# Attention half of the mixer's output projection moved to split float32r products, with new overlaid weight and activation buffers

A Trainium2 kernel in raw Bass, reviewed for correctness before it was run.

## The reference

~~~python
import math
import jax, jax.numpy as jnp
from jax import lax
import numpy as np
D_MODEL = 1024
BATCH = 1
SEQ = 256
DEPTH = 2
D_MIX = D_MODEL
D_ATTN = D_MIX // 2
D_CONV = D_MIX - D_ATTN
N_HEADS = 4
QK_NOPE = 128
QK_ROPE = 64
V_HEAD = D_ATTN // N_HEADS
Q_LORA = 256
KV_LORA = 128
CONV_WIDTH = 3
D_IN = Q_LORA + KV_LORA + QK_ROPE + 3 * D_CONV
ROPE_BASE = 10000.0
Q_BLOCK = 128
D_FF = 2816
N_EXPERTS = 8
TOP_K = 2
D_FF_EXPERT = 3584
N_DENSE = (DEPTH + 1) // 2
N_MOE = DEPTH // 2
RMS_EPS = 1e-6
LN_EPS = 1e-5
DEEPNORM_ALPHA = (2 * DEPTH) ** 0.25
DEEPNORM_BETA = (8 * DEPTH) ** -0.25
ADA_INIT_SCALE = 0.1
kernel_name = "hybrid_mla_shortconv_moe_deepnorm_adaln"
def rms_norm(x, g):
    xf = x.astype(jnp.float32)
    y = xf * lax.rsqrt(jnp.mean(xf * xf, axis=-1, keepdims=True) + RMS_EPS)
    return (y * g.astype(jnp.float32)).astype(x.dtype)
def layer_norm(x, g, b):
    xf = x.astype(jnp.float32)
    mu = jnp.mean(xf, axis=-1, keepdims=True)
    var = jnp.mean(jnp.square(xf - mu), axis=-1, keepdims=True)
    y = (xf - mu) * lax.rsqrt(var + LN_EPS) * g.astype(jnp.float32) + b.astype(jnp.float32)
    return y.astype(x.dtype)
def rope_angles(positions):
    inv_freq = ROPE_BASE ** (-jnp.arange(0, QK_ROPE, 2, dtype=jnp.float32) / QK_ROPE)
    ang = positions.astype(jnp.float32)[..., None] * inv_freq
    return jnp.cos(ang), jnp.sin(ang)
def apply_rope(x, cos, sin):
    half = x.shape[-1] // 2
    x1 = x[..., :half].astype(jnp.float32)
    x2 = x[..., half:].astype(jnp.float32)
    y = jnp.concatenate([x1 * cos - x2 * sin, x2 * cos + x1 * sin], axis=-1)
    return y.astype(x.dtype)
def causal_mla_attention(q_nope, q_rope, k_nope, k_rope, v):
    b, s, h, _ = q_nope.shape
    nb = s // Q_BLOCK
    scale = (QK_NOPE + QK_ROPE) ** -0.5
    qn = q_nope.reshape(b, nb, Q_BLOCK, h, QK_NOPE).transpose(1, 0, 2, 3, 4)
    qr = q_rope.reshape(b, nb, Q_BLOCK, h, QK_ROPE).transpose(1, 0, 2, 3, 4)
    key_pos = jnp.arange(s)
    def one_block(args):
        qn_b, qr_b, i = args
        sc = (jnp.einsum('bqhd,bkhd->bhqk', qn_b, k_nope)
              + jnp.einsum('bqhr,bkr->bhqk', qr_b, k_rope)).astype(jnp.float32) * scale
        q_pos = i * Q_BLOCK + jnp.arange(Q_BLOCK)
        mask = key_pos[None, :] <= q_pos[:, None]
        sc = jnp.where(mask[None, None], sc, jnp.finfo(jnp.float32).min)
        p = jax.nn.softmax(sc, axis=-1).astype(v.dtype)
        return jnp.einsum('bhqk,bkhd->bqhd', p, v)
    out = lax.map(one_block, (qn, qr, jnp.arange(nb)))
    return out.transpose(1, 0, 2, 3, 4).reshape(b, s, h * V_HEAD)
def causal_short_conv(u, w):
    s = u.shape[1]
    up = jnp.pad(u, ((0, 0), (CONV_WIDTH - 1, 0), (0, 0)))
    return sum(w[j] * up[:, j:j + s] for j in range(CONV_WIDTH))
def hybrid_mixer(h, cos, sin, w_in, q_norm_g, kv_norm_g, w_uq, w_ukv, conv_w, mix_norm_g, w_o):
    b, s, _ = h.shape
    z = h @ w_in
    o1 = Q_LORA
    o2 = o1 + KV_LORA
    o3 = o2 + QK_ROPE
    o4 = o3 + D_CONV
    o5 = o4 + D_CONV
    c_q, c_kv, k_rope = z[..., :o1], z[..., o1:o2], z[..., o2:o3]
    gate_b, gate_c, u = z[..., o3:o4], z[..., o4:o5], z[..., o5:]
    q = (rms_norm(c_q, q_norm_g) @ w_uq).reshape(b, s, N_HEADS, QK_NOPE + QK_ROPE)
    kv = (rms_norm(c_kv, kv_norm_g) @ w_ukv).reshape(b, s, N_HEADS, QK_NOPE + V_HEAD)
    q_nope, q_rope = q[..., :QK_NOPE], q[..., QK_NOPE:]
    k_nope, v = kv[..., :QK_NOPE], kv[..., QK_NOPE:]
    q_rope = apply_rope(q_rope, cos[:, :, None, :], sin[:, :, None, :])
    k_rope = apply_rope(k_rope, cos, sin)
    attn = causal_mla_attention(q_nope, q_rope, k_nope, k_rope, v)
    conv = gate_b * causal_short_conv(gate_c * u, conv_w)
    y = jnp.concatenate([rms_norm(attn, mix_norm_g[:D_ATTN]),
                         rms_norm(conv, mix_norm_g[D_ATTN:])], axis=-1)
    return y @ w_o
def swiglu(h, wg, wu, wd):
    return (jax.nn.silu(h @ wg) * (h @ wu)) @ wd
def top2_moe(h, router_w, router_b, wg, wu, wd):
    b, s, d = h.shape
    t = h.reshape(b * s, d)
    logits = (t @ router_w).astype(jnp.float32) + router_b.astype(jnp.float32)
    top_v, top_i = lax.top_k(logits, TOP_K)
    gates = jax.nn.softmax(top_v, axis=-1)
    combine = jnp.sum(jax.nn.one_hot(top_i, N_EXPERTS, dtype=jnp.float32) * gates[..., None], axis=1)
    combine = combine.astype(h.dtype)
    out = jnp.zeros_like(t)
    for e in range(N_EXPERTS):
        out = out + combine[:, e:e + 1] * swiglu(t, wg[e], wu[e], wd[e])
    return out.reshape(b, s, d)
def setup_inputs(seed: int = 0) -> dict:
    key = jax.random.key(seed)
    ks = iter(jax.random.split(key, 32))
    nrm = lambda shape, std: jax.random.normal(next(ks), shape, jnp.float32) * std
    gain = lambda shape: 1.0 + nrm(shape, 0.01)
    L = DEPTH
    x = nrm((BATCH, SEQ, D_MODEL), 1.0)
    c = nrm((BATCH, D_MODEL), 1.0)
    positions = (jnp.arange(SEQ, dtype=jnp.int32)[None, :]
                 + jax.random.randint(next(ks), (BATCH, 1), 0, 1024, dtype=jnp.int32))
    b_ada = nrm((L, 6, D_MODEL), 0.01)
    b_ada = b_ada.at[:, 2].add(1.0).at[:, 5].add(1.0).reshape(L, 6 * D_MODEL)
    return {
        "x": x,
        "c": c,
        "positions": positions,
        "w_in": nrm((L, D_MODEL, D_IN), D_MODEL ** -0.5),
        "q_norm_g": gain((L, Q_LORA)),
        "kv_norm_g": gain((L, KV_LORA)),
        "w_uq": nrm((L, Q_LORA, N_HEADS * (QK_NOPE + QK_ROPE)), Q_LORA ** -0.5),
        "w_ukv": nrm((L, KV_LORA, N_HEADS * (QK_NOPE + V_HEAD)), KV_LORA ** -0.5),
        "conv_w": nrm((L, CONV_WIDTH, D_CONV), CONV_WIDTH ** -0.5),
        "mix_norm_g": gain((L, D_MIX)),
        "w_o": nrm((L, D_MIX, D_MODEL), D_MIX ** -0.5 * DEEPNORM_BETA),
        "w_ada": nrm((L, D_MODEL, 6 * D_MODEL), D_MODEL ** -0.5 * ADA_INIT_SCALE),
        "b_ada": b_ada,
        "ln1_g": gain((L, D_MODEL)),
        "ln1_b": nrm((L, D_MODEL), 0.01),
        "ln2_g": gain((L, D_MODEL)),
        "ln2_b": nrm((L, D_MODEL), 0.01),
        "ffn_w_gate": nrm((N_DENSE, D_MODEL, D_FF), D_MODEL ** -0.5),
        "ffn_w_up": nrm((N_DENSE, D_MODEL, D_FF), D_MODEL ** -0.5),
        "ffn_w_down": nrm((N_DENSE, D_FF, D_MODEL), D_FF ** -0.5 * DEEPNORM_BETA),
        "moe_router_w": nrm((N_MOE, D_MODEL, N_EXPERTS), D_MODEL ** -0.5),
        "moe_router_b": nrm((N_MOE, N_EXPERTS), 0.01),
        "moe_w_gate": nrm((N_MOE, N_EXPERTS, D_MODEL, D_FF_EXPERT), D_MODEL ** -0.5),
        "moe_w_up": nrm((N_MOE, N_EXPERTS, D_MODEL, D_FF_EXPERT), D_MODEL ** -0.5),
        "moe_w_down": nrm((N_MOE, N_EXPERTS, D_FF_EXPERT, D_MODEL), D_FF_EXPERT ** -0.5 * DEEPNORM_BETA),
    }
def reference(x, c, positions, w_in, q_norm_g, kv_norm_g, w_uq, w_ukv, conv_w, mix_norm_g, w_o,
              w_ada, b_ada, ln1_g, ln1_b, ln2_g, ln2_b, ffn_w_gate, ffn_w_up, ffn_w_down,
              moe_router_w, moe_router_b, moe_w_gate, moe_w_up, moe_w_down):
    cos, sin = rope_angles(positions)
    c_act = jax.nn.silu(c)
    for l in range(DEPTH):
        mod = (c_act @ w_ada[l] + b_ada[l])[:, None, :]
        shift1, scale1, gate1, shift2, scale2, gate2 = jnp.split(mod, 6, axis=-1)
        h = x * (1 + scale1) + shift1
        y = hybrid_mixer(h, cos, sin, w_in[l], q_norm_g[l], kv_norm_g[l], w_uq[l], w_ukv[l],
                         conv_w[l], mix_norm_g[l], w_o[l])
        x = layer_norm(DEEPNORM_ALPHA * x + gate1 * y, ln1_g[l], ln1_b[l])
        h = x * (1 + scale2) + shift2
        if l % 2 == 0:
            i = l // 2
            f = swiglu(h, ffn_w_gate[i], ffn_w_up[i], ffn_w_down[i])
        else:
            i = l // 2
            f = top2_moe(h, moe_router_w[i], moe_router_b[i], moe_w_gate[i], moe_w_up[i], moe_w_down[i])
        x = layer_norm(DEEPNORM_ALPHA * x + gate2 * f, ln2_g[l], ln2_b[l])
    return x
_drawn_inputs = setup_inputs
def setup_inputs(seed=0):
    import zlib
    import numpy as np
    out = dict(_drawn_inputs(seed))
    spreads = {}
    factors = {'q_norm_g': 6.894,
     'kv_norm_g': 8.0,
     'mix_norm_g': 8.0,
     'ln1_g': 2.713,
     'ln2_g': 3.415,
     'moe_router_b': 31.567,
     'ln2_b': 2.863}
    for name, (base, spread) in spreads.items():
        noise = np.random.default_rng([zlib.crc32(name.encode()), seed]).standard_normal(out[name].shape)
        drawn = base * np.exp(spread * noise) if base else spread * noise
        out[name] = __import__('jax').numpy.asarray(drawn.astype(out[name].dtype))
    for name, factor in factors.items():
        out[name] = (out[name] * factor).astype(out[name].dtype)
    return out
~~~

## The kernel before

This version passed the check below.

Parts that the change does not touch are left out, as marked.

~~~python
from contextlib import ExitStack
import numpy as np
import concourse.bass as bass
from concourse import mybir
F32 = mybir.dt.float32
F32R = mybir.dt.float32r
I32 = mybir.dt.int32
ALU = mybir.AluOpType
ACT = mybir.ActivationFunctionType
AX_X = mybir.AxisListType.X
P = 128
D = 1024
KC = D // P
T = 256
TT = T // P
L = 2
HEADS, NOPE, ROPE, VH = 4, 128, 64, 128
HALF = ROPE // 2
Q_LORA, KV_LORA = 256, 128
ZA = Q_LORA + KV_LORA + ROPE
D_CONV = 512
CC = D_CONV // P
FF = 2816
FF_STEPS = FF // 256
E = 8
FE = 3584
E_STEPS = FE // 512
OVER = 3
ITEMS = E + OVER
SCALE = float(NOPE + ROPE) ** -0.5
ALPHA = float((2 * L) ** 0.25)
RMS_EPS, LN_EPS = 1e-6, 1e-5
MASKED = -1e30
ROPE_BASE = 10000.0
TWO_PI = 2.0 * np.pi
RING = 7
SLOT = 4096
RING_PAD = 224
HALF_PAD = 128
MIX_PAD = 40
UNIT = 1024
SRING = 4
HEAD = 4
SCATTER_BANKS = ((5, 6), (7, 2))
GATE_BANKS = (0, 7)
FF_UNITS = 6 * (FF_STEPS - 1) + 2
E_UNITS = 12 * E_STEPS
E_LOADS = 3 * E_STEPS
SMALL = (("q_norm_g", Q_LORA // P), ("kv_norm_g", KV_LORA // P), ("mix_norm_g", KC), ("conv_w", 3 * CC),
         ("ln1_g", KC), ("ln1_b", KC), ("ln2_g", KC), ("ln2_b", KC))
PRM_AT = {name: L * sum(rows for _, rows in SMALL[:n]) for n, (name, _) in enumerate(SMALL)}
PRM = L * sum(rows for _, rows in SMALL)
PRM_LOADS = len(SMALL)
VECS = 6
GATES = (2, 5)
BANK7 = [("ada", 0, 0, 0), "params", ("ada", 0, 1, 0)]
PE_ROWS = (1, 2, 3)
# ... lines 58 to 61 left out
ADA_ORDER = [("ada", l, n) for l in range(L) for n in range(2 * VECS)]
FF_ADA = [("ada", 0, 10), ("ada", 0, 11)] + [("ada", 1, n) for n in range(FF_STEPS - 2)]
EARLY = 4
MIX_UNITS = 12
MRING = 3
MIX_ADA = (((5, 6), (7,), (8, 9)), ((), (9, 10), (11,)))
# ... lines 68 to 80 left out
def trunk(nc, a, out):
    with ExitStack() as ctx:
        def sb(name, shape, dt=F32, stack=ctx):
            return stack.enter_context(nc.sbuf_tensor(name, shape, dt))
        sems = {}
        def sem(name):
            sems[name] = ctx.enter_context(nc.semaphore(name))
            return sems[name]
        ps = ctx.enter_context(nc.psum_tensor("ps", [P, 8, 512], F32))
        sb("ring_pad", [P, RING_PAD])
        ring = ExitStack()
        raw = [sb(f"raw{k}", [P, SLOT], stack=ring) for k in range(RING)]
        ring.close()
        low = [sb(f"low{k}", [P, SLOT], F32R) for k in range(RING)]
        x_sb = sb("x_sb", [P, TT, D])
        yv = sb("yv", [P, TT, D])
        h_t = sb("h_t", [P, KC, T])
        ln_g = sb("ln_g", [P, D])
        ln_b = sb("ln_b", [P, D])
        gate1 = sb("gate1", [P, D])
        front = ExitStack()
        gate2 = sb("gate2", [P, D], stack=front)
        front.close()
        hx_hi0 = sb("hx_hi0", [P, KC // 2, T], F32R)
        ada_acc = sb("ada_acc", [P, 2, D])
        ada_bias = sb("ada_bias", [P, D])
        att_tmp = sb("att_tmp", [P, D], stack=front)
        front.close()
        hx_hi1 = sb("hx_hi1", [P, KC // 2, T], F32R)
        hx_lo0 = sb("hx_lo0", [P, KC // 2, T], F32R)
        ident = sb("ident", [P, P])
        c_col = sb("c_col", [P, KC])
# ... lines 113 to 171 left out
        xn_rows = nc.dram_tensor("xn_rows", [T, D], F32, kind="Internal").ap()
        sb("mix_pad", [P, MIX_PAD])
        mix = ExitStack()
        zn = sb("zn", [P, TT, Q_LORA + KV_LORA], stack=mix)
        kr = sb("kr", [P, TT, 2, 2, ROPE], stack=mix)
        cq_t = sb("cq_t", [P, 2, T], stack=mix)
        ckv_t = sb("ckv_t", [P, T], stack=mix)
        kr_t = sb("kr_t", [P, 2, T], stack=mix)
        qr = sb("qr", [P, TT, HEADS, ROPE], stack=mix)
        qr_t = sb("qr_t", [P, 2, T], stack=mix)
        late = ExitStack()
        qn_t = sb("qn_t", [P, HEADS, T], stack=late)
        kn_t = sb("kn_t", [P, HEADS, T], stack=late)
        v_sb = sb("v_sb", [P, TT, HEADS * VH], stack=late)
        late.close()
        w_mix = sb("w_mix", [P, MRING, UNIT], F32R, mix)
        gb_t = sb("gb_t", [P, CC, T], stack=mix)
        gc_t = sb("gc_t", [P, CC, T], stack=mix)
        cv = sb("cv", [P, CC, T], stack=late)
        late.close()
        hx_lo1 = sb("hx_lo1", [P, KC // 2, T], F32R, mix)
        cu = sb("cu", [P, CC, T + 2], stack=mix)
        mix.close()
        hx_hi, hx_lo = (hx_hi0, hx_hi1), (hx_lo0, hx_lo1)
        rp_k = cu[:, 0, 2:].rearrange("p (k t r) -> p k t r", k=4, t=TT)
        rp_q = cv[:, :, :].rearrange("p k (t h r) -> p k t h r", t=TT, h=HEADS)
        p0 = zn[:, :, :].rearrange("p t n -> p (t n)")[:, 0:HEADS * P].rearrange("p (h s) -> p h s", h=HEADS)
        p1, cv_t, a_t = gb_t, gc_t, cv
        p_t0, p_t1 = qn_t, kn_t[:, :, 0:P]
        sq = h_t[:, 0:CC, :]
        ff = ExitStack()
        sb("half_pad", [P, HALF_PAD], stack=ff)
        w_hi = sb("w_hi", [P, SRING, UNIT], F32R, ff)
        h_hi = sb("h_hi", [P, KC, T], F32R, ff)
        h_lo = sb("h_lo", [P, KC, T], F32R, ff)
        sil = sb("sil", [P, 512], stack=ff)
        hid_hi = sb("hid_hi", [P, 512], F32R, ff)
        hid_lo = sb("hid_lo", [P, 512], F32R, ff)
        hid = h_t[:, 4:8, P:T]
        sel = h_t[:, 0:2, P:T]
        sel_t = h_lo[:, 0:2, P:T]
        y_hi = (h_hi[:, 0:4, P:T], h_hi[:, 4:8, P:T])
        y_lo = (hid_hi, hid_lo)
# ... lines 215 to 234 left out
        hx_hi_ready, hx_lo_ready = sem("hx_hi_ready"), sem("hx_lo_ready")
        mix_hi, mix_lo, mix_used = sem("mix_hi"), sem("mix_lo"), sem("mix_used")
        gb_ready, gc_ready, cu_ready = sem("gb_ready"), sem("gc_ready"), sem("cu_ready")
        ssq_ready, rms_ready, zn_ready = sem("ssq_ready"), sem("rms_ready"), sem("zn_ready")
        znt_mm, znt_ready = sem("znt_mm"), sem("znt_ready")
        qn_mm, kn_mm, qr_mm, v_mm = sem("qn_mm"), sem("kn_mm"), sem("qr_mm"), sem("v_mm")
        qn_ready, kn_ready, qr_ready, v_ready = (sem("qn_ready"), sem("kn_ready"), sem("qr_ready"),
                                                 sem("v_ready"))
        qrt_mm, qrt_ready = sem("qrt_mm"), sem("qrt_ready")
        score_mm, max_ready, exp_ready, prob_ready = (sem("score_mm"), sem("max_ready"), sem("exp_ready"),
                                                      sem("prob_ready"))
        pt_mm, pt_ready = sem("pt_mm"), sem("pt_ready")
        conv_ready, conv_sq, conv_scaled = sem("conv_ready"), sem("conv_sq"), sem("conv_scaled")
        gstd_ready, grr_ready = sem("gstd_ready"), sem("grr_ready")
        yc_mm, yc_ready = sem("yc_mm"), sem("yc_ready")
        attn_mm, attn_sq, attn_scaled, ya_mm = sem("attn_mm"), sem("attn_sq"), sem("attn_scaled"), sem("ya_mm")
        var_ready, std_ready = sem("var_ready"), sem("std_ready")
        silu_done, hid_done = sem("silu_done"), sem("hid_done")
        hidt_mm, hid_hi_ready, hid_lo_ready = sem("hidt_mm"), sem("hid_hi_ready"), sem("hid_lo_ready")
        logit_mm, rel_ready, expo_ready, chosen_ready = (sem("logit_mm"), sem("rel_ready"), sem("expo_ready"),
                                                         sem("chosen_ready"))
        place_mm, plan_ready = sem("place_mm"), sem("plan_ready")
        sel_ready, token_mm, selt_ready = sem("sel_ready"), sem("token_mm"), sem("selt_ready")
        rows_stored, row_ready, slot_rows_full = sem("rows_stored"), sem("row_ready"), sem("slot_rows_full")
        xg_mm, xg_ready, xg_hi_ready, xg_lo_ready = (sem("xg_mm"), sem("xg_ready"), sem("xg_hi_ready"),
                                                     sem("xg_lo_ready"))
        y_ready, y_lo_ready, scatter_mm, acc_ready = (sem("y_ready"), sem("y_lo_ready"), sem("scatter_mm"),
                                                      sem("acc_ready"))
        ff_mm, ff0_mm = sem("ff_mm"), sem("ff0_mm")
        res_added, z_ready = sem("res_added"), sem("z_ready")
        xg2_ready, xg2_hi = sem("xg2_ready"), sem("xg2_hi")
# ... lines 266 to 322 left out
        L0 = len(loads)
        def slot_of(name):
            return raw[place_of[name]][:, :]
        def low_of(name):
            return low[place_of[name]][:, :]
        def wait_load(eng, name):
# ... lines 329 to 342 left out
        XT_BANK = ((0, 2), (2, 5), (0, 2), (0, 2))
        ACT_C, DVE_C = (0, 1, 2, 3), (4, 5, 6, 7)
# ... lines 345 to 352 left out
        def bank7(use):
            return BANK7.index(use)
        def prm_col(l, name, k=0, n=1):
            base = PRM_AT[name] + l * dict(SMALL)[name] + k
            return prm[:, base:base + n]
        block = ctx.enter_context(nc.Block())
        @block.sync
        def _(sp):
            sp.dma_start(c_col[:, :], a["c"].rearrange("a (k p) -> p (a k)", p=P),
                         allow_slow_non_contiguous=True).then_inc(c_loaded, 16)
            for n, (name, parts, _) in enumerate(loads):
# ... lines 364 to 366 left out
                for lo, hi, chunks, src in parts:
                    dst = raw[n % RING][:, lo:hi].rearrange("p (c n) -> p c n", c=chunks)
                    sp.dma_start(dst, src).then_inc(half_full[n] if n < EARLY and lo == 0 else slot_full[n % RING], 16)
                if name == ("ada", 0, 3):
                    for t in range(TT):
# ... lines 372 to 436 left out
        def _(act):
# ... lines 438 to 442 left out
            def ada_init(k):
                if k >= 2:
                    act.wait_ge(bank7_full, bank7(("ada", (k - 2) // VECS, (k - 2) % VECS,
                                                   1 if (k - 2) % VECS in GATES else 0)) + 1)
                act.activation(ada_acc[:, k % 2, :], ada_bias[:, :], ACT.Copy, scale=ident[:, k:k + 1]).then_inc(ada_set, 1)
            def drain_ada(l, vec, part=0):
                use = bank7(("ada", l, vec, part))
                act.wait_ge(bank7_full, use + 1)
                if vec in GATES:
                    act.activation((gate1 if vec == 2 else gate2)[:, part * 512:(part + 1) * 512], ps[:, 7, :],
                                   ACT.Copy).then_inc(bank7_free, 1)
                else:
                    row = {0: 0, 1: 1, 3: 2, 4: 3}[vec]
                    one = vec in (1, 4)
                    act.activation(modc[:, l, row, :], ps[:, 7, 0:KC], ACT.Identity,
                                   bias=ones[:, 0:1] if one else eps[:, 2:3]).then_inc(bank7_free, 1)
                k = l * VECS + vec
                if part == (1 if vec in GATES else 0) and k + 2 < L * VECS:
                    ada_init(k + 2)
            def modulate(v, l, row, last, t):
# ... lines 463 to 469 left out
                for c in range(KC) if v >= 1 and t == 0 else ACT_C:
                    act.wait_ge(xt_mm, TT * KC * v + KC * t + (c | 3) + 1)
                    act.activation(h_t[:, c, tok], ps[:, XT_BANK[v][t] + c // 4, (c % 4) * P:(c % 4 + 1) * P], ACT.Identity,
                                   scale=scale[:, c:c + 1], bias=shift[:, c:c + 1]).then_inc(ht_ready, 1)
            def layer_std(k, t):
                act.wait_ge(var_ready, TT * k + t + 1)
# ... lines 476 to 497 left out
            drain_ada(0, 0)
            act.wait_ge(bank7_full, bank7("params") + 1)
            act.activation(prm[:, :], ps[:, 7, 0:PRM], ACT.Copy).then_inc(bank7_free, 1)
            drain_ada(0, 1)
            def mixer(l):
# ... lines 503 to 510 left out
                def unit(n):
# ... lines 512 to 514 left out
                    if n >= MRING:
                        act.wait_ge(mix_used, g - MRING + 1)
                    act.activation(w_mix[:, n % MRING, :], slot_of(name)[:, at:at + UNIT], ACT.Copy).then_inc(mix_hi, 1)
                def halve(b):
                    if b == 0:
                        act.wait_ge(ht_ready, HT[2 * l] + (8 if l == 0 else 12))
                    else:
                        act.wait_ge(ht2_ready, HT2[2 * l] + (8 if l == 0 else 4))
                    act.activation(hx_hi[b][:, :, :], h_t[:, 4 * b:4 * b + 4, :], ACT.Copy).then_inc(hx_hi_ready, 1)
                halve(0)
                unit(0)
# ... lines 526 to 538 left out
                act.activation(rms[:, 0, :], ssq[:, 0, :], ACT.Sqrt, scale=1.0 / Q_LORA, bias=eps[:, 0:1])
                act.activation(rms[:, 1, :], ssq[:, 1, :], ACT.Sqrt, scale=1.0 / KV_LORA, bias=eps[:, 0:1]).then_inc(rms_ready, 1)
                for n in range(3, 6):
                    unit(n)
                act.wait_ge(mix_used, MIX_UNITS * l + 4)
                act.activation(gb_t[:, :, :].rearrange("p c t -> p (c t)"), ps[:, 0:2, :].rearrange("p b n -> p (b n)"),
                               ACT.Copy).then_inc(gb_ready, 1)
                for n in range(6, 9):
                    unit(n)
                act.wait_ge(mix_used, MIX_UNITS * l + 8)
                act.activation(gc_t[:, :, :].rearrange("p c t -> p (c t)"), ps[:, 2:4, :].rearrange("p b n -> p (b n)"),
                               ACT.Copy).then_inc(gc_ready, 1)
                unit(9)
                unit(10)
# ... lines 553 to 555 left out
                act.activation(ckv_t[:, :], ps[:, 5, 0:T], ACT.Copy, scale=prm_col(l, "kv_norm_g"))
                act.activation(kr_t[:, :, :].rearrange("p a t -> p (a t)"), ps[:, 6, :], ACT.Copy).then_inc(znt_ready, 1)
                unit(11)
                ln_rows(2 * l)
# ... lines 560 to 564 left out
                act.activation(qn_t[:, :, :].rearrange("p c t -> p (c t)"), ps[:, 2:4, :].rearrange("p b n -> p (b n)"),
                               ACT.Copy).then_inc(qn_ready, 1)
                if l == 0:
                    drain_ada(0, 2, 1)
                act.wait_ge(v_mm, l + 1)
                act.activation(v_sb[:, :, :], ps[:, 0:2, :], ACT.Copy).then_inc(v_ready, 1)
                if l == 0:
                    drain_ada(0, 3)
                act.wait_ge(conv_ready, l + 1)
                act.activation(sq[:, :, :], cv[:, :, :], ACT.Square).then_inc(conv_sq, 1)
                act.wait_ge(bank7_full, bank7(("ssq_conv", l)) + 1)
                act.activation(gstd[:, 0, :], ps[:, 7, 0:TT], ACT.Sqrt, scale=1.0 / D_CONV,
                               bias=eps[:, 0:1]).then_inc(bank7_free, 1)
                for t in range(TT):
                    act.wait_ge(max_ready, TT * l + t + 1)
                    p = p0 if t == 0 else p1
                    for h in range(HEADS):
                        e = act.activation(p[:, h, :], p[:, h, :], ACT.Exp, scale=SCALE, bias=nmx[:, t, h:h + 1],
                                           accum_out=den[:, t, h:h + 1])
                    e.then_inc(exp_ready, 1)
                act.wait_ge(grr_ready, l + 1)
                if l >= 1:
                    act.wait_ge(x_ready, TT * 2 * l)
                for t in range(TT):
                    act.wait_ge(yc_mm, TT * l + t + 1)
                    for half, bank in enumerate(((0, 1), (3, 6))[t]):
                        e = act.activation(yv[:, t, half * 512:(half + 1) * 512], ps[:, bank, :], ACT.Copy,
                                           scale=grr[:, 0, t:t + 1])
                    e.then_inc(yc_ready, 1)
                if l == 0:
                    drain_ada(0, 4)
                else:
                    drain_ada(1, 5, 0)
                act.wait_ge(pt_mm, 3 * l + 1)
                act.activation(p_t0[:, :, 0:P], ps[:, 0, :].rearrange("p (h q) -> p h q", h=HEADS), ACT.Copy).then_inc(pt_ready, 1)
                act.wait_ge(pt_mm, 3 * l + 3)
                act.activation(p_t1[:, :, :], ps[:, 3, :].rearrange("p (h q) -> p h q", h=HEADS), ACT.Copy).then_inc(pt_ready, 1)
                if l == 1:
                    drain_ada(1, 5, 1)
                act.wait_ge(attn_mm, l + 1)
                act.activation(sq[:, 0:2, :], ps[:, 2, :].rearrange("p (h q) -> p h q", h=2), ACT.Square)
                act.activation(sq[:, 2:4, :], ps[:, 4, :].rearrange("p (h q) -> p h q", h=2), ACT.Square).then_inc(attn_sq, 1)
                act.wait_ge(bank7_full, bank7(("ssq_attn", l)) + 1)
                act.activation(gstd[:, 1, :], ps[:, 7, 0:TT], ACT.Sqrt, scale=1.0 / 512,
                               bias=eps[:, 0:1]).then_inc(bank7_free, 1)
            mixer(0)
            def ff_silu(s):
                if s == 0:
                    act.wait_ge(ff0_mm, 1)
                else:
                    act.wait_ge(unit_used, ff_first_unit(s) + 4)
                    act.wait_ge(hid_done, s)
                act.activation(sil[:, :], ps[:, 0, :], ACT.Silu).then_inc(silu_done, 1)
            def ff_hid(s):
                act.wait_ge(hid_done, s + 1)
                if s >= 1:
                    act.wait_ge(unit_used, ff_first_unit(s + 1))
                act.activation(hid_hi[:, :].rearrange("p (f n) -> p f n", f=4), hid, ACT.Copy).then_inc(hid_hi_ready, 1)
            def ff_unit(name, lo, u):
                if lo == 0:
                    wait_load(act, name)
                if u >= SRING:
                    act.wait_ge(unit_used, u - SRING + 1)
                act.activation(w_hi[:, u % SRING, :], slot_of(name)[:, lo:lo + UNIT], ACT.Copy).then_inc(unit_hi, 1)
            def drain_ff_ada(i):
                l, n = FF_ADA[i][1:]
# ... lines 631 to 637 left out
            act.wait_ge(ht_ready, HT[1] + 12)
            act.activation(h_hi[:, 0:4, :], h_t[:, 0:4, :], ACT.Copy).then_inc(h_hi_ready, 1)
            act.wait_ge(ht2_ready, HT2[1] + 4)
            act.activation(h_hi[:, 4:8, :], h_t[:, 4:8, :], ACT.Copy).then_inc(h_hi_ready, 1)
            for k in range(4):
                ff_unit(("gu", 1), k * UNIT, k)
# ... lines 644 to 665 left out
            def moe_hi(i, k):
# ... lines 667 to 670 left out
                act.activation(w_hi[:, (FF_UNITS + k) % SRING, :],
                               raw[moe_slot(m)][:, (k % 4) * UNIT:(k % 4 + 1) * UNIT], ACT.Copy).then_inc(unit_hi, 1)
            for k in range(HEAD):
                moe_hi(0, k)
# ... lines 675 to 683 left out
            def gathered(i):
# ... lines 685 to 689 left out
                act.wait_ge(xg_ready, i + 1)
                act.activation(xg_hi[:, 0:KC // 2, :], xg[:, 0:KC // 2, :], ACT.Copy).then_inc(xg_hi_ready, 1)
            gathered(0)
            def item(i, head, tail):
# ... lines 694 to 701 left out
                for k in range(HEAD if head else 0, E_UNITS):
                    moe_hi(i, k)
                    for what, j in after.get(k, ()):
# ... lines 705 to 710 left out
                        else:
                            act.wait_ge(hidt_mm, i * E_STEPS + (j + 1))
                            act.activation(hid_hi[:, :], ps[:, 2, :], ACT.Copy).then_inc(hid_hi_ready, 1)
                if tail:
                    gathered(i + 1)
# ... lines 716 to 718 left out
                for half in range(2):
                    act.activation(y_hi[half], ps[:, 3 + half, :].rearrange("p (f n) -> p f n", f=4), ACT.Copy).then_inc(y_ready, 1)
                if tail:
                    moe_hi(i + 1, 2)
# ... lines 723 to 737 left out
        def _(dve):
# ... lines 739 to 768 left out
            def modulate(v, l, row, last, t):
# ... lines 770 to 775 left out
                for c in DVE_C:
                    dve.wait_ge(xt_mm, TT * KC * v + KC * t + (c | 3) + 1)
                    dve.tensor_scalar(h_t[:, c, tok], ps[:, XT_BANK[v][t] + c // 4, (c % 4) * P:(c % 4 + 1) * P],
                                      scale[:, c:c + 1], shift[:, c:c + 1], ALU.mult, ALU.add).then_inc(ht2_ready, 1)
            def fold(v):
                l, row, name = v // 2, 2 * (v % 2), ("ln1", "ln2")[(v - 1) % 2]
# ... lines 782 to 794 left out
            def normalise(k, t):
# ... lines 796 to 798 left out
                link(dve.reciprocal(rstd[:, t:t + 1], std[:, t:t + 1]))
                dve.tensor_scalar(y, y, meanvar[:, t, 0:1], rstd[:, t:t + 1], ALU.subtract, ALU.mult).then_inc(xn_ready, 1)
            dve.memset(cu[:, :, 0:2], 0.0)
            dve.wait_ge(consts, 1)
# ... lines 803 to 840 left out
            def mixer(l, behind):
# ... lines 842 to 844 left out
                def unit(n):
                    name, at, g = mix_weight(l, n)
                    dve.wait_ge(mix_hi, g + 1)
                    dve.tensor_tensor(low_of(name)[:, at:at + UNIT], slot_of(name)[:, at:at + UNIT],
                                      w_mix[:, n % MRING, :].bitcast(F32), ALU.subtract).then_inc(mix_lo, 1)
                def halve(b):
                    dve.wait_ge(hx_hi_ready, 2 * l + b + 1)
                    dve.tensor_tensor(hx_lo[b][:, :, :], h_t[:, 4 * b:4 * b + 4, :], hx_hi[b][:, :, :].bitcast(F32),
                                      ALU.subtract).then_inc(hx_lo_ready, 1)
                if l == 0:
                    angle_table()
# ... lines 856 to 880 left out
                for n, c in sums[MIX_UNITS - 3 if l == 0 else 0:]:
                    ada_part(l, n, c, c + 1)
                dve.wait_ge(mix_used, MIX_UNITS * (l + 1))
                dve.wait_ge(gc_ready, l + 1)
                dve.tensor_tensor(cu[:, :, 2:], ps[:, 0:2, :].rearrange("p b (c t) -> p (b c) t", c=2), gc_t[:, :, :],
# ... lines 886 to 901 left out
                for c in range(CC):
                    dve.tensor_scalar(cv[:, c, :], cu[:, c, 2:], prm_col(l, "conv_w", 2 * CC + c), None, ALU.mult).then_inc(dve_order, 1)
                count[0] += CC
                for j in (1, 0):
                    dve.wait_ge(dve_order, count[0])
                    for c in range(CC):
                        dve.scalar_tensor_tensor(cv[:, c, :], cu[:, c, j:j + T], prm_col(l, "conv_w", j * CC + c),
                                                 cv[:, c, :], ALU.mult, ALU.add).then_inc(dve_order, 1)
                    count[0] += CC
                dve.wait_ge(dve_order, count[0])
                dve.wait_ge(gb_ready, l + 1)
                dve.tensor_tensor(cv[:, :, :], cv[:, :, :], gb_t[:, :, :], ALU.mult).then_inc(conv_ready, 1)
                dve.wait_ge(conv_ready, l + 1)
                for c in range(CC):
# ... lines 916 to 924 left out
                dve.wait_ge(score_mm, TT * l + 2)
                s1 = ps[:, 4:6, :].rearrange("p b (h s) -> p (b h) s", h=2)
                dve.tensor_copy(p1[:, :, 0:P], s1[:, :, 0:P])
                link(dve.tensor_tensor(p1[:, :, P:T], s1[:, :, P:T], mask, ALU.add))
                link(dve.tensor_reduce(mx[:, 1, :], p1[:, :, :], AX_X, ALU.max))
                dve.tensor_scalar(nmx[:, 1, :], mx[:, 1, :], -SCALE, None, ALU.mult).then_inc(max_ready, 1)
                dve.wait_ge(bank7_free, bank7(("ssq_conv", l)) + 1)
                dve.reciprocal(grr[:, 0, :], gstd[:, 0, :]).then_inc(grr_ready, 1)
                for t in range(TT):
                    dve.wait_ge(exp_ready, TT * l + t + 1)
                    link(dve.reciprocal(rden[:, t, :], den[:, t, :]))
                    p = p0 if t == 0 else p1
                    for h in range(HEADS):
                        ins = dve.tensor_scalar(p[:, h, :], p[:, h, :], rden[:, t, h:h + 1], None, ALU.mult)
                    ins.then_inc(prob_ready, 1)
                dve.wait_ge(pt_mm, 3 * l + 2)
                dve.tensor_copy(p_t0[:, :, P:T], ps[:, 1, :].rearrange("p (h q) -> p h q", h=HEADS)).then_inc(pt_ready, 1)
                dve.wait_ge(attn_mm, l + 1)
                dve.wait_ge(attn_sq, l + 1)
                for h in range(HEADS):
                    ins = dve.tensor_scalar(a_t[:, h, :], ps[:, 2 + 2 * (h // 2), (h % 2) * T:(h % 2 + 1) * T],
                                            prm_col(l, "mix_norm_g", h), None, ALU.mult)
                ins.then_inc(attn_scaled, 1)
                dve.wait_ge(yc_ready, TT * (l + 1))
                if l >= 1:
                    dve.wait_ge(x_ready, TT * 2 * l)
                dve.wait_ge(bank7_free, bank7(("ada", l, 2, 1)) + 1)
                for t in range(TT):
                    link(dve.tensor_tensor(yv[:, t, :], yv[:, t, :], gate1[:, :], ALU.mult))
                    link(dve.scalar_tensor_tensor(yv[:, t, :], x_sb[:, t, :], ALPHA, yv[:, t, :], ALU.mult, ALU.add))
                dve.wait_ge(bank7_free, bank7(("ssq_attn", l)) + 1)
                link(dve.reciprocal(grr[:, 1, :], gstd[:, 1, :]))
                def gated(t, half, cols):
                    dve.wait_ge(ya_mm, 2 * TT * l + 2 * t + half + 1)
                    link(dve.scalar_tensor_tensor(att_tmp[:, cols], ps[:, (0, 5)[t] + half, :], grr[:, 1, t:t + 1],
                                                  gate1[:, cols], ALU.mult, ALU.mult))
                    link(dve.tensor_tensor(yv[:, t, cols], yv[:, t, cols], att_tmp[:, cols], ALU.add))
                fold(2 * l + 1)
# ... lines 963 to 969 left out
            def ff_unit(name, lo, u):
                dve.wait_ge(unit_hi, u + 1)
                dve.tensor_tensor(low_of(name)[:, lo:lo + UNIT], slot_of(name)[:, lo:lo + UNIT],
                                  w_hi[:, u % SRING, :].bitcast(F32), ALU.subtract).then_inc(unit_lo, 1)
            def hidden(n):
                dve.wait_ge(silu_done, n + 1)
                dve.tensor_tensor(hid, ps[:, 1, :].rearrange("p (f n) -> p f n", f=4),
                                  sil[:, :].rearrange("p (f n) -> p f n", f=4), ALU.mult).then_inc(hid_done, 1)
            def hidden_lo(n, value):
                dve.wait_ge(hid_hi_ready, n + 1)
                dve.tensor_tensor(hid_lo[:, :].rearrange("p (f n) -> p f n", f=4), value,
                                  hid_hi[:, :].bitcast(F32).rearrange("p (f n) -> p f n", f=4),
                                  ALU.subtract).then_inc(hid_lo_ready, 1)
            dve.wait_ge(x_loaded, 16 * TT)
            mixer(0, lambda t: None)
            for half in range(2):
                c0 = slice(4 * half, 4 * half + 4)
                dve.wait_ge(h_hi_ready, half + 1)
                dve.tensor_tensor(h_lo[:, c0, :], h_t[:, c0, :], h_hi[:, c0, :].bitcast(F32),
                                  ALU.subtract).then_inc(h_lo_ready, 1)
            for k in range(4):
                ff_unit(("gu", 1), k * UNIT, k)
# ... lines 992 to 1027 left out
            def moe_lo(i, k):
# ... lines 1029 to 1032 left out
                dve.tensor_tensor(low[moe_slot(m)][:, part], raw[moe_slot(m)][:, part],
                                  w_hi[:, q, :].bitcast(F32), ALU.subtract).then_inc(unit_lo, 1)
            def head_lo(t):
                moe_lo(0, 2 * t)
# ... lines 1037 to 1050 left out
            for t in range(TT):
                dve.tensor_scalar(expo[:, t, :], logit[:, t, :], top[:, t, 0:1], None, ALU.subtract).then_inc(rel_ready, 1) \
                    if t == TT - 1 else dve.tensor_scalar(expo[:, t, :], logit[:, t, :], top[:, t, 0:1], None, ALU.subtract)
                dve.tensor_scalar(above[:, t, :], logit[:, t, :], top[:, t, 1:2], None, ALU.is_gt)
# ... lines 1055 to 1216 left out
        def _(pe):
# ... lines 1218 to 1267 left out
            pe.wait_ge(prm_loaded, 16 * PRM_LOADS)
            pe.transpose(ps[:, 7, 0:PRM], prm_rows[:, :], ident[0:PRM, 0:PRM]).then_inc(bank7_full, 1)
            wait_load(pe, ("ada", 0, 2))
            for _ in range(3):
# ... lines 1272 to 1274 left out
            turn_input(0, 1)
            def three(o, x_hi, x_lo, hi, lo, first, last):
                pe.matmul(o, x_lo, hi, start=first, stop=False, skip_group_check=True)
                pe.matmul(o, x_hi, lo, start=False, stop=False, skip_group_check=True)
                return pe.matmul(o, x_hi, hi, start=False, stop=last, skip_group_check=True)
            def mixer(l):
# ... lines 1281 to 1294 left out
                def channels(first, bank):
                    for k in range(4):
# ... lines 1297 to 1301 left out
                        for n in range(CC):
                            for c in range(2):
                                cols, cc = slice(n * P, (n + 1) * P), (2 * k + c) % 4
                                m = three(ps[:, bank + n // 2, (n % 2) * T:(n % 2 + 1) * T], hi[:, c, cols], lo[:, c, cols],
                                          hx_hi[k // 2][:, cc, :], hx_lo[k // 2][:, cc, :],
                                          k == 0 and n % 2 == 0 and c == 0, k == 3 and n % 2 == 1 and c == 1)
                        m.then_inc(mix_used, 1)
                channels(0, 0)
                channels(4, 2)
# ... lines 1311 to 1372 left out
                for t in range(TT):
                    for c in range(CC):
                        m = pe.matmul(ps[:, 7, t:t + 1], sq[:, c, t * P:(t + 1) * P], ones[:, 0:1],
                                      start=(c == 0), stop=(c == CC - 1))
                m.then_inc(bank7_full, 1)
                pe.wait_ge(conv_scaled, l + 1)
                pe.wait_ge(v_ready, l + 1)
# ... lines 1380 to 1394 left out
                    m = pe.transpose(ps[:, 0, h * P:(h + 1) * P], p0[:, h, :], ident[:, :])
                m.then_inc(pt_mm, 1)
                pe.wait_ge(prob_ready, TT * l + 2)
                pe.wait_ge(yc_ready, TT * l + 2)
                for bank, s in ((1, 0), (3, 1)):
                    for h in range(HEADS):
                        m = pe.transpose(ps[:, bank, h * P:(h + 1) * P], p1[:, h, s * P:(s + 1) * P], ident[:, :])
                    m.then_inc(pt_mm, 1)
                if l == 1:
                    ada(1, 5, 1)
                pe.wait_ge(pt_ready, 3 * (l + 1))
                for h in range(HEADS):
                    bank, o = 2 + 2 * (h // 2), (h % 2) * T
                    pe.matmul(ps[:, bank, o:o + T], v_sb[:, 0, h * VH:(h + 1) * VH], p_t0[:, h, :], start=True, stop=False)
                    m = pe.matmul(ps[:, bank, o + P:o + T], v_sb[:, 1, h * VH:(h + 1) * VH], p_t1[:, h, :], start=False, stop=True)
                m.then_inc(attn_mm, 1)
                pe.wait_ge(attn_sq, l + 1)
                use_bank7(("ssq_attn", l))
                for t in range(TT):
                    for c in range(HEADS):
                        m = pe.matmul(ps[:, 7, t:t + 1], sq[:, c, t * P:(t + 1) * P], ones[:, 0:1],
                                      start=(c == 0), stop=(c == HEADS - 1))
                m.then_inc(bank7_full, 1)
                pe.wait_ge(attn_scaled, l + 1)
                wait_load(pe, ("oa", l))
                oa = slot_of(("oa", l)).rearrange("p (c n) -> p c n", c=4)
                for t in range(TT):
                    for half in range(2):
                        for c in range(4):
                            if t == 1 and half == 1 and c == 2:
                                turn_input(2 * l + 1, 0)
                            m = pe.matmul(ps[:, (0, 5)[t] + half, :], a_t[:, c, t * P:(t + 1) * P],
                                          oa[:, c, half * 512:(half + 1) * 512], start=(c == 0), stop=(c == 3))
                        m.then_inc(ya_mm, 1)
            mixer(0)
            def ff_first(t, what):
                w = slot_of(("gu", 0))[:, what * 2048:(what + 1) * 2048].rearrange("p (c n) -> p c n", c=KC)
                for f in range(2):
                    for c in range(KC):
                        pe.wait_ge(*chunk_ready(1, t, c))
                        m = pe.matmul(ps[:, what, f * T + t * P:f * T + (t + 1) * P], w[:, c, f * P:(f + 1) * P],
                                      h_t[:, c, t * P:(t + 1) * P], start=(c == 0), stop=(c == KC - 1))
                return m
            def ff_rows(s, what, bank):
                for k in range(2):
                    u = ff_first_unit(s) + 2 * what + k
                    pe.wait_ge(unit_lo, u + 1)
                    hi = w_hi[:, u % SRING, :].rearrange("p (c n) -> p c n", c=4)
                    at = (2 * what + k) * UNIT
                    lo = low_of(("gu", s))[:, at:at + UNIT].rearrange("p (c n) -> p c n", c=4)
# ... lines 1445 to 1451 left out
            def ff_down(s):
                pe.wait_ge(hid_lo_ready, s + 1)
                last = s == FF_STEPS - 1
                def part(f, t, half):
                    u = (FF_UNITS - 2 if last else ff_first_unit(s + 1) + 4) + f
                    pe.wait_ge(unit_lo, u + 1)
# ... lines 1458 to 1471 left out
                else:
                    for f in range(2):
# ... lines 1474 to 1476 left out
                        m.then_inc(unit_used, 1)
            def ff_ada(i, part):
                l, n = FF_ADA[i][1:]
                if n % 2 and (part == 0 or n // 2 in GATES):
# ... lines 1481 to 1521 left out
            pe.matmul(ps[:, 4, 64 + 2 * E:64 + 3 * E], ones[:, :], chosen[:, 0, :], start=True, stop=False)
            pe.matmul(ps[:, 4, 64 + 2 * E:64 + 3 * E], ones[:, :], chosen[:, 1, :], start=False, stop=True).then_inc(place_mm, 1)
            def gather(i):
                pe.wait_ge(sel_ready, i + 1)
# ... lines 1526 to 1623 left out
_INS = ['x', 'c', 'positions', 'w_in', 'q_norm_g', 'kv_norm_g', 'w_uq', 'w_ukv', 'conv_w', 'mix_norm_g', 'w_o',
        'w_ada', 'b_ada', 'ln1_g', 'ln1_b', 'ln2_g', 'ln2_b', 'ffn_w_gate', 'ffn_w_up', 'ffn_w_down',
        'moe_router_w', 'moe_router_b', 'moe_w_gate', 'moe_w_up', 'moe_w_down']
def kernel(**inputs):
# ... lines 1628 to 1633 left out
    for name in _INS:
        v = _np.ascontiguousarray(inputs[name])
        arrays[f"in_{name}_dram"] = v
        args[name] = nc.dram_tensor(f"in_{name}_dram", v.shape, _mybir.dt.from_np(v.dtype), kind="ExternalInput").ap()
    out = nc.dram_tensor("out_0_dram", (1, T, D), _mybir.dt.float32, kind="ExternalOutput").ap()
# ... lines 1639 to 1642 left out
~~~

## The change

The attention part of the output projection used plain fp32 matmuls. The change splits weights and scaled attention output into float32r high and low parts and forms each product with `three`, as the channel projections and feed-forward already do. The high weight parts go into memory idle at that point (`w_oa0` in the back half of `h_t`, `hx_lo0`, and the old `gc_t` and `gb_t`), while the low parts overwrite the ring slot in place. Attention completion is signalled per PSUM bank so ScalarE and VectorE can work on different banks, and the sum-of-squares matmuls move behind the first output half.

~~~diff
--- before.py
+++ after.py
@@ -93,9 +93,13 @@
         ring.close()
         low = [sb(f"low{k}", [P, SLOT], F32R) for k in range(RING)]
         x_sb = sb("x_sb", [P, TT, D])
         yv = sb("yv", [P, TT, D])
-        h_t = sb("h_t", [P, KC, T])
+        turned = ExitStack()
+        h_t = sb("h_t", [P, KC, T], stack=turned)
+        turned.close()
+        sb("h_front", [P, KC // 2, T])
+        w_oa0 = sb("w_oa0", [P, UNIT], F32R)
         ln_g = sb("ln_g", [P, D])
         ln_b = sb("ln_b", [P, D])
         gate1 = sb("gate1", [P, D])
         front = ExitStack()
@@ -184,20 +188,25 @@
         kn_t = sb("kn_t", [P, HEADS, T], stack=late)
         v_sb = sb("v_sb", [P, TT, HEADS * VH], stack=late)
         late.close()
         w_mix = sb("w_mix", [P, MRING, UNIT], F32R, mix)
-        gb_t = sb("gb_t", [P, CC, T], stack=mix)
-        gc_t = sb("gc_t", [P, CC, T], stack=mix)
+        gb_t = sb("gb_t", [P, CC, T], stack=late)
+        gc_t = sb("gc_t", [P, CC, T], stack=late)
+        late.close()
+        w_oa3 = sb("w_oa3", [P, UNIT], F32R, mix)
+        w_oa2 = sb("w_oa2", [P, UNIT], F32R, mix)
         cv = sb("cv", [P, CC, T], stack=late)
         late.close()
         hx_lo1 = sb("hx_lo1", [P, KC // 2, T], F32R, mix)
         cu = sb("cu", [P, CC, T + 2], stack=mix)
         mix.close()
+        w_oa = (w_oa0[:, :], hx_lo0[:, :, :].rearrange("p c t -> p (c t)"), w_oa2[:, :], w_oa3[:, :])
+        a_hi, a_lo = hx_lo1, w_mix[:, 1, :].rearrange("p (h t) -> p h t", h=HEADS)
         hx_hi, hx_lo = (hx_hi0, hx_hi1), (hx_lo0, hx_lo1)
         rp_k = cu[:, 0, 2:].rearrange("p (k t r) -> p k t r", k=4, t=TT)
         rp_q = cv[:, :, :].rearrange("p k (t h r) -> p k t h r", t=TT, h=HEADS)
         p0 = zn[:, :, :].rearrange("p t n -> p (t n)")[:, 0:HEADS * P].rearrange("p (h s) -> p h s", h=HEADS)
-        p1, cv_t, a_t = gb_t, gc_t, cv
+        p1, cv_t = gb_t, gc_t
         p_t0, p_t1 = qn_t, kn_t[:, :, 0:P]
         sq = h_t[:, 0:CC, :]
         ff = ExitStack()
         sb("half_pad", [P, HALF_PAD], stack=ff)
@@ -246,8 +255,9 @@
         pt_mm, pt_ready = sem("pt_mm"), sem("pt_ready")
         conv_ready, conv_sq, conv_scaled = sem("conv_ready"), sem("conv_sq"), sem("conv_scaled")
         gstd_ready, grr_ready = sem("gstd_ready"), sem("grr_ready")
         yc_mm, yc_ready = sem("yc_mm"), sem("yc_ready")
+        oa_hi, oa_lo, a_hi_ready = sem("oa_hi"), sem("oa_lo"), sem("a_hi_ready")
         attn_mm, attn_sq, attn_scaled, ya_mm = sem("attn_mm"), sem("attn_sq"), sem("attn_scaled"), sem("ya_mm")
         var_ready, std_ready = sem("var_ready"), sem("std_ready")
         silu_done, hid_done = sem("silu_done"), sem("hid_done")
         hidt_mm, hid_hi_ready, hid_lo_ready = sem("hidt_mm"), sem("hid_hi_ready"), sem("hid_lo_ready")
@@ -581,8 +591,14 @@
                     for h in range(HEADS):
                         e = act.activation(p[:, h, :], p[:, h, :], ACT.Exp, scale=SCALE, bias=nmx[:, t, h:h + 1],
                                            accum_out=den[:, t, h:h + 1])
                     e.then_inc(exp_ready, 1)
+                def out_unit(c):
+                    act.activation(w_oa[c], slot_of(("oa", l))[:, c * UNIT:(c + 1) * UNIT], ACT.Copy).then_inc(oa_hi, 1)
+                act.wait_ge(mix_used, MIX_UNITS * (l + 1))
+                wait_load(act, ("oa", l))
+                out_unit(0)
+                out_unit(1)
                 act.wait_ge(grr_ready, l + 1)
                 if l >= 1:
                     act.wait_ge(x_ready, TT * 2 * l)
                 for t in range(TT):
@@ -598,13 +614,21 @@
                 act.wait_ge(pt_mm, 3 * l + 1)
                 act.activation(p_t0[:, :, 0:P], ps[:, 0, :].rearrange("p (h q) -> p h q", h=HEADS), ACT.Copy).then_inc(pt_ready, 1)
                 act.wait_ge(pt_mm, 3 * l + 3)
                 act.activation(p_t1[:, :, :], ps[:, 3, :].rearrange("p (h q) -> p h q", h=HEADS), ACT.Copy).then_inc(pt_ready, 1)
+                out_unit(2)
+                out_unit(3)
                 if l == 1:
                     drain_ada(1, 5, 1)
-                act.wait_ge(attn_mm, l + 1)
-                act.activation(sq[:, 0:2, :], ps[:, 2, :].rearrange("p (h q) -> p h q", h=2), ACT.Square)
-                act.activation(sq[:, 2:4, :], ps[:, 4, :].rearrange("p (h q) -> p h q", h=2), ACT.Square).then_inc(attn_sq, 1)
+                for b in range(2):
+                    act.wait_ge(attn_mm, 2 * l + b + 1)
+                    for h in (2 * b, 2 * b + 1):
+                        act.activation(a_hi[:, h, :], ps[:, 2 + 2 * b, (h % 2) * T:(h % 2 + 1) * T], ACT.Copy,
+                                       scale=prm_col(l, "mix_norm_g", h)).then_inc(a_hi_ready, 1)
+                for b in range(2):
+                    act.wait_ge(attn_scaled, HEADS * l + 2 * b + 2)
+                    e = act.activation(sq[:, 2 * b:2 * b + 2, :], ps[:, 2 + 2 * b, :].rearrange("p (h q) -> p h q", h=2), ACT.Square)
+                e.then_inc(attn_sq, 1)
                 act.wait_ge(bank7_full, bank7(("ssq_attn", l)) + 1)
                 act.activation(gstd[:, 1, :], ps[:, 7, 0:TT], ACT.Sqrt, scale=1.0 / 512,
                                bias=eps[:, 0:1]).then_inc(bank7_free, 1)
             mixer(0)
@@ -936,16 +960,25 @@
                     p = p0 if t == 0 else p1
                     for h in range(HEADS):
                         ins = dve.tensor_scalar(p[:, h, :], p[:, h, :], rden[:, t, h:h + 1], None, ALU.mult)
                     ins.then_inc(prob_ready, 1)
+                def out_unit(c):
+                    part = slice(c * UNIT, (c + 1) * UNIT)
+                    dve.wait_ge(oa_hi, 4 * l + c + 1)
+                    dve.tensor_tensor(low_of(("oa", l))[:, part], slot_of(("oa", l))[:, part], w_oa[c].bitcast(F32),
+                                      ALU.subtract).then_inc(oa_lo, 1)
+                out_unit(0)
+                out_unit(1)
                 dve.wait_ge(pt_mm, 3 * l + 2)
                 dve.tensor_copy(p_t0[:, :, P:T], ps[:, 1, :].rearrange("p (h q) -> p h q", h=HEADS)).then_inc(pt_ready, 1)
-                dve.wait_ge(attn_mm, l + 1)
-                dve.wait_ge(attn_sq, l + 1)
+                out_unit(2)
+                out_unit(3)
+                dve.wait_ge(attn_mm, 2 * (l + 1))
                 for h in range(HEADS):
-                    ins = dve.tensor_scalar(a_t[:, h, :], ps[:, 2 + 2 * (h // 2), (h % 2) * T:(h % 2 + 1) * T],
-                                            prm_col(l, "mix_norm_g", h), None, ALU.mult)
-                ins.then_inc(attn_scaled, 1)
+                    dve.wait_ge(a_hi_ready, HEADS * l + 2 * (h // 2) + 2)
+                    dve.scalar_tensor_tensor(a_lo[:, h, :], ps[:, 2 + 2 * (h // 2), (h % 2) * T:(h % 2 + 1) * T],
+                                             prm_col(l, "mix_norm_g", h), a_hi[:, h, :].bitcast(F32),
+                                             ALU.mult, ALU.subtract).then_inc(attn_scaled, 1)
                 dve.wait_ge(yc_ready, TT * (l + 1))
                 if l >= 1:
                     dve.wait_ge(x_ready, TT * 2 * l)
                 dve.wait_ge(bank7_free, bank7(("ada", l, 2, 1)) + 1)
@@ -1406,27 +1439,31 @@
                 for h in range(HEADS):
                     bank, o = 2 + 2 * (h // 2), (h % 2) * T
                     pe.matmul(ps[:, bank, o:o + T], v_sb[:, 0, h * VH:(h + 1) * VH], p_t0[:, h, :], start=True, stop=False)
                     m = pe.matmul(ps[:, bank, o + P:o + T], v_sb[:, 1, h * VH:(h + 1) * VH], p_t1[:, h, :], start=False, stop=True)
-                m.then_inc(attn_mm, 1)
-                pe.wait_ge(attn_sq, l + 1)
-                use_bank7(("ssq_attn", l))
-                for t in range(TT):
-                    for c in range(HEADS):
-                        m = pe.matmul(ps[:, 7, t:t + 1], sq[:, c, t * P:(t + 1) * P], ones[:, 0:1],
-                                      start=(c == 0), stop=(c == HEADS - 1))
-                m.then_inc(bank7_full, 1)
-                pe.wait_ge(attn_scaled, l + 1)
-                wait_load(pe, ("oa", l))
-                oa = slot_of(("oa", l)).rearrange("p (c n) -> p c n", c=4)
+                    if h % 2 == 1:
+                        m.then_inc(attn_mm, 1)
+                low = low_of(("oa", l))
                 for t in range(TT):
                     for half in range(2):
                         for c in range(4):
                             if t == 1 and half == 1 and c == 2:
                                 turn_input(2 * l + 1, 0)
-                            m = pe.matmul(ps[:, (0, 5)[t] + half, :], a_t[:, c, t * P:(t + 1) * P],
-                                          oa[:, c, half * 512:(half + 1) * 512], start=(c == 0), stop=(c == 3))
+                            if t == 0 and half == 0:
+                                pe.wait_ge(oa_lo, 4 * l + c + 1)
+                                pe.wait_ge(attn_scaled, HEADS * l + c + 1)
+                            cols, tok = slice(half * 512, (half + 1) * 512), slice(t * P, (t + 1) * P)
+                            m = three(ps[:, (0, 5)[t] + half, :], a_hi[:, c, tok], a_lo[:, c, tok], w_oa[c][:, cols],
+                                      low[:, c * UNIT + half * 512:c * UNIT + (half + 1) * 512], c == 0, c == 3)
                         m.then_inc(ya_mm, 1)
+                        if t == 0 and half == 0:
+                            pe.wait_ge(attn_sq, l + 1)
+                            use_bank7(("ssq_attn", l))
+                            for tt in range(TT):
+                                for c in range(HEADS):
+                                    m = pe.matmul(ps[:, 7, tt:tt + 1], sq[:, c, tt * P:(tt + 1) * P], ones[:, 0:1],
+                                                  start=(c == 0), stop=(c == HEADS - 1))
+                            m.then_inc(bank7_full, 1)
             mixer(0)
             def ff_first(t, what):
                 w = slot_of(("gu", 0))[:, what * 2048:(what + 1) * 2048].rearrange("p (c n) -> p c n", c=KC)
                 for f in range(2):
~~~

## The check

The check is the build for the chip, then a run in the instruction-level simulator with its race detector on. The run must end, and the outputs must be finite and agree with the reference within bounds. The ways it can end:

A. it passes
B. a data race: two accesses to the same memory (SBUF, PSUM or DRAM) that nothing orders, a PSUM bank conflict among them
C. a semaphore race: a wait that different increments can meet, or an increment or clear that is not ordered with a wait and can change what the wait sees
D. deadlock or hang: instructions wait on each other for ever, whether the build finds the cycle, the simulator stops, or the run times out
E. NaN or inf turns up in an output or on the way
F. wrong values: finite, but they differ from the reference by more than the check allows
G. a read of memory that was never written or still holds another tile's data, or an access out of bounds
H. the build refuses the kernel: no space, an operand or instruction that the hardware rules do not allow, or a check of the builder such as low-precision accumulation
I. the chip stops the program with an error

## The review, before the run

The greatest risk is the overlays, so each is followed from its last old reader to its next writer.

**`w_oa0`** covers `h_t[:, 4:8]`.
- ACT writes it after `act.wait_ge(mix_used, MIX_UNITS * (l + 1))` and after `max_ready`. That is past the channel matmuls, both `halve` steps and everything the scores depend on. `sq` uses only chunks 0 to 3.
- PE last reads it at t=1, half=1, c=0. `turn_input(2 * l + 1, 0)` is issued at c=2, and `modulate` rewrites `h_t` only after `xt_mm`. This is the tightest margin, and program order on PE closes it.

**`w_oa[1]`** is `hx_lo0`. Its old readers are the channel matmuls, covered by the same `mix_used` wait. `att_tmp` lies over `hx_hi1`, so it does not collide.

**`w_oa2`** lies over `gc_t`/`cv_t`. ACT has waited `yc_mm` for both t before `out_unit(2)`, so the conv projection has finished reading.

**`w_oa3`** lies over `gb_t`/`p1`. The wait `pt_mm, 3 * l + 3` covers all transposes of `p1`.

**`a_hi`** is `hx_lo1`, over `cv`. PE waited `conv_sq` and `conv_scaled` before the attention matmuls, and ACT waits `attn_mm`, so the last reads of `cv` are ordered.

**`a_lo`** is `w_mix[:, 1, :]`, over `kn_t` and therefore `p_t1`. DVE waits `attn_mm, 2 * (l + 1)`, meaning both banks, before its first write. A wait for only the first bank would have raced with heads 2 and 3.

**Feed-forward overlap.** Counted in floats from the start of the mix region, `w_hi` is 128–4224, `h_hi` 4224–6272 and `h_lo` 6272–8320. `a_lo` is 4608–5632, `w_oa3` 6656–7680, `w_oa2` 7680–8704 and `a_hi` 8704–9728. `h_hi` is written after `ht_ready, HT[1] + 12`, which needs the t=1 transposes and so every output matmul. `w_hi` touches none of the new buffers, so an early `moe_hi` is harmless.

**Ring slot.** DVE writes `low_of(("oa", l))` in place after `oa_hi`, and ACT has already read that unit. PE reads it after `oa_lo`. PE no longer calls `wait_load`, but ACT does and the chain is transitive. The slot's release is not shown; `ya_mm` still marks its last read.

**Counts per layer.** `attn_mm` 2, `a_hi_ready` 4, `attn_scaled` 4, `oa_hi` 4, `oa_lo` 4, `attn_sq` 1. All visible waits use matching bases (`2 * l`, `HEADS * l`, `4 * l`). Each semaphore has one incrementing engine.

**PSUM.**
- Bank 2: ACT reads heads 0 and 1, then DVE after `a_hi_ready` 4l+2, then ACT's square after `attn_scaled` 4l+2. Bank 4 is the same with 4l+4. ACT and DVE never share a bank at once, which matters because the Trainium skill's PSUM page counts read against read as a collision.
- PE writes bank 0 after `pt_ready`. It has passed `attn_scaled` and `attn_sq` before `turn_input` reuses banks 2 and 3.
- Sum-of-squares matmuls in bank 7 sit between closed groups.

**Deadlock.** DVE's first two units need only ACT units issued before ACT's `grr_ready` wait. Units 2 and 3 need `pt_mm`, which needs `prob_ready` and `yc_ready`, both earlier. ACT waits for `attn_scaled` only after issuing all four `a_hi`. PE's `attn_sq` wait sits after the first output half, which needs `attn_scaled` but not `attn_sq`. ACT waits earlier for the `oa` load; the loads seven places back should be mixer weights or ada pieces consumed before the scores.

**Build and numerics.** Sizes match exactly: `h_front` plus `w_oa0` equals `h_t`, and the mix layout keeps its offsets. Every matmul operand is F32R and written through an F32R view. `scalar_tensor_tensor` takes one PSUM tensor. The local `low` in PE's `mixer` does not disturb `low_of`, whose closure is the outer list. `three` starts only at c=0 and drops only lo·lo.

**Least trusted place.** The hidden lines: a leftover use of `attn_mm` or `attn_scaled` with old counts, of `a_t`, or of the outer `low` inside PE's `mixer`, or a load order that makes the earlier `wait_load` circular. Nothing shown suggests any of these.

Chances: A 0.82, B 0.06, C 0.01, D 0.04, E 0.01, F 0.02, G 0.01, H 0.03, I 0.00.

Forecast: A

## The result

The version passed the check. It also gave the right result on a Trainium2 chip.

## An earlier try

An earlier version of this change read memory that it had not written, or went out of bounds:

~~~text
RuntimeError: Attempt to read data for sbuf tensor v_sb (id: 103) accessed memory that's potentially conflicting with
  - w_mix (line 84, 
~~~

From that version to this one:

~~~diff
--- before.py
+++ after.py
@@ -194,19 +194,19 @@
         late.close()
         w_oa3 = sb("w_oa3", [P, UNIT], F32R, mix)
         w_oa2 = sb("w_oa2", [P, UNIT], F32R, mix)
         cv = sb("cv", [P, CC, T], stack=late)
         late.close()
         hx_lo1 = sb("hx_lo1", [P, KC // 2, T], F32R, mix)
         cu = sb("cu", [P, CC, T + 2], stack=mix)
         mix.close()
         w_oa = (w_oa0[:, :], hx_lo0[:, :, :].rearrange("p c t -> p (c t)"), w_oa2[:, :], w_oa3[:, :])
-        a_hi, a_lo = (w_mix[:, k, :].rearrange("p (h t) -> p h t", h=HEADS) for k in (2, 1))
+        a_hi, a_lo = hx_lo1, w_mix[:, 1, :].rearrange("p (h t) -> p h t", h=HEADS)
         hx_hi, hx_lo = (hx_hi0, hx_hi1), (hx_lo0, hx_lo1)
         rp_k = cu[:, 0, 2:].rearrange("p (k t r) -> p k t r", k=4, t=TT)
         rp_q = cv[:, :, :].rearrange("p k (t h r) -> p k t h r", t=TT, h=HEADS)
         p0 = zn[:, :, :].rearrange("p t n -> p (t n)")[:, 0:HEADS * P].rearrange("p (h s) -> p h s", h=HEADS)
         p1, cv_t = gb_t, gc_t
         p_t0, p_t1 = qn_t, kn_t[:, :, 0:P]
         sq = h_t[:, 0:CC, :]
         ff = ExitStack()
         sb("half_pad", [P, HALF_PAD], stack=ff)
@@ -966,18 +966,19 @@
                     dve.wait_ge(oa_hi, 4 * l + c + 1)
                     dve.tensor_tensor(low_of(("oa", l))[:, part], slot_of(("oa", l))[:, part], w_oa[c].bitcast(F32),
                                       ALU.subtract).then_inc(oa_lo, 1)
                 out_unit(0)
                 out_unit(1)
                 dve.wait_ge(pt_mm, 3 * l + 2)
                 dve.tensor_copy(p_t0[:, :, P:T], ps[:, 1, :].rearrange("p (h q) -> p h q", h=HEADS)).then_inc(pt_ready, 1)
                 out_unit(2)
                 out_unit(3)
+                dve.wait_ge(attn_mm, 2 * (l + 1))
                 for h in range(HEADS):
                     dve.wait_ge(a_hi_ready, HEADS * l + 2 * (h // 2) + 2)
                     dve.scalar_tensor_tensor(a_lo[:, h, :], ps[:, 2 + 2 * (h // 2), (h % 2) * T:(h % 2 + 1) * T],
                                              prm_col(l, "mix_norm_g", h), a_hi[:, h, :].bitcast(F32),
                                              ALU.mult, ALU.subtract).then_inc(attn_scaled, 1)
                 dve.wait_ge(yc_ready, TT * (l + 1))
                 if l >= 1:
                     dve.wait_ge(x_ready, TT * 2 * l)
                 dve.wait_ge(bank7_free, bank7(("ada", l, 2, 1)) + 1)
~~~

## Why

The change creates no memory. It reuses bytes whose old readers are finished, so the argument is about last reads.

**The earlier try decides the main point.** Counted in floats from the start of the mix region, `w_mix` is 3584–6656. `qn_t` lies under `w_mix[:, 0]`, `kn_t` under `w_mix[:, 1]` (4608–5632), and `v_sb` under `w_mix[:, 2]` (5632–6656).

The earlier try took `a_hi` from `w_mix[:, 2, :]`. The change also signals `attn_mm` once per bank, so ACT may write `a_hi[:, 0]` and `a_hi[:, 1]` once heads 0 and 1 are done. `a_hi[:, 1]` covers columns 256–511 of that block, which are `v_sb[:, 0, 256:512]`. PE still reads those as `v_sb[:, 0, h * VH:(h + 1) * VH]` for heads 2 and 3. The tool refused a read of `v_sb` as conflicting with `w_mix`.

The final version uses `a_hi, a_lo = hx_lo1, ...`. `hx_lo1` lies at 8704–9728, over `cv`. PE passes `pe.wait_ge(conv_scaled, l + 1)` before the attention matmuls, and ACT waits for `attn_mm`, which PE raises later. No attention operand lies there.

**`a_lo`** lies over `kn_t`, hence `p_t1`. Both are laid out by head with 256 columns each, so `a_lo[:, h]` touches only head h of `p_t1`. The per-head waits on `a_hi_ready` already put that write after head h's matmul. The added `dve.wait_ge(attn_mm, 2 * (l + 1))` is stronger: no attention read of the layer remains when `a_lo` writes any part of `w_mix`. If the tool judges conflicts by whole tensors, that wait is needed for `v_sb` too. Omitting only this wait was not run.

**The high weight parts.**
- Units 0 and 1 go into the back half of `h_t` and into `hx_lo0`, after `act.wait_ge(mix_used, MIX_UNITS * (l + 1))`.
- Unit 2 goes over `cv_t`, after ACT has passed `yc_mm` for both values of t.
- Unit 3 goes over `p1`, after `act.wait_ge(pt_mm, 3 * l + 3)`, the last transposes of `p1`. Issuing it before that wait could overwrite probabilities (not run).

**The hand-over to the next stage.** `modulate` rewrites `h_t`, including the bytes of `w_oa0`, after `xt_mm`. PE issues `turn_input(2 * l + 1, 0)` at c=2 of the last output group, after the last read of `w_oa[0]` at c=0. The sum-of-squares reads of `sq` also come earlier in PE's program. Moving the turn before c=0 would let the weights be overwritten (not run).

**PSUM.** For each of banks 2 and 4 the order is ACT's scaled copy, DVE's subtraction, then ACT's square. `a_hi_ready` orders the first pair, and `act.wait_ge(attn_scaled, HEADS * l + 2 * b + 2)` the second. Without the second, ACT and DVE could read one bank together (not run).

**Counts and numbers.** Per layer `attn_mm` rises by 2, and `oa_hi`, `oa_lo`, `a_hi_ready` and `attn_scaled` by 4 each, matching the bases in the waits. `a_lo` is the scaled PSUM value minus the rounded `a_hi`, and `three` drops only the low-by-low product.

The pass covers lines not printed here, such as the release of the `oa` ring slot and the waits inside `turn_input`. It does not show how wide any margin is. The tool message is cut short, so it does not say which head or which write clashed.

## On a chip

The version also gave the right result on a Trainium2 chip, so a working run there is not left open. The Trainium skill's "PSUM — Partial Sum Buffer" page says two engines in one bank and quadrant at once raise an error, reads against reads included. By the code, waits order ACT and DVE in banks 2 and 4; nothing shown says how often the chip was run or how close the values came to the bound.

## The review in hindsight

The forecast was right. The deciding step was following each overlay from its last old reader, above all "`a_hi` is `hx_lo1`, over `cv`", closed by `conv_sq` and `conv_scaled` on PE and `attn_mm` on ACT. That placement is one of the two things that changed after the failed try.

One argument was wrong. The review says of `a_lo`: "A wait for only the first bank would have raced with heads 2 and 3." It assumed that a write for head 0 could hit operands of heads 2 and 3. `a_lo[:, h]` and `kn_t[:, h]` are the same 256 columns, and the writes for heads 2 and 3 already need `a_hi_ready` at `HEADS * l + 4`, hence both banks. By bytes there was no race. The danger of per-bank signalling in the earlier try was `v_sb` under `w_mix[:, 2]`; no new buffer of the reviewed version lies there, and the review does not mention it.

Two statements are loose. The turn inside the output groups, `turn_input(2 * l + 1, 0)`, goes to banks 2 and 3 in layer 0 but to banks 0 and 1 in layer 1, since `XT_BANK[3]` starts at bank 0. "Every matmul operand is F32R" holds for the new products, not for the fp32 attention and sum-of-squares matmuls.

## What to carry to other kernels

When one completion signal is split into finer ones, look again at every buffer whose reuse relied on the coarse signal. A write allowed after the first part may land on operands that the later parts still read, as `a_hi` over `v_sb` could in the earlier try. Work out overlays in element offsets per head and per token half, because two layouts of equal size may line up head by head, as `a_lo` and `kn_t` do, or cross, as `a_hi` and `v_sb` did. In PSUM, order two reading engines on one bank as well, since the Trainium skill's "PSUM — Partial Sum Buffer" page counts reads of one bank and quadrant at once as a collision.
